# A change to a kernel

A Trainium2 kernel in raw Bass. Each change is traced through the code before it is run; then its result is given, and at the end why.

## The inputs

From the reference program:

~~~python
D_MODEL = 1024
BATCH = 1
SEQ = 256
DEPTH = 1
N_MIXERS = 2
EPS = 1e-5
CONV_WIDTH = 31
CONF_INNER = D_MODEL
SSM_EXPAND = 2
D_INNER = SSM_EXPAND * D_MODEL
SSM_HEAD_DIM = 64
SSM_HEADS = D_INNER // SSM_HEAD_DIM
SSM_GROUPS = 8
SSM_STATE = 128
SSM_CONV = 4
SSD_CHUNK = 128
SSM_CONV_DIM = D_INNER + 2 * SSM_GROUPS * SSM_STATE
SSM_IN_WIDTH = 2 * D_INNER + 2 * SSM_GROUPS * SSM_STATE + SSM_HEADS
N_EXPERTS = 32
TOP_K = 4
D_FF = D_MODEL
SWIGLU_LIMIT = 7.0
SWIGLU_ALPHA = 1.702
MOE_BLOCK = 256
kernel_name = 'hybrid_conformer_mamba2_moe_adaln'
~~~

The reference program's inputs, by name, type and shape:

~~~text
x: float32 [1, 256, 1024]
c: float32 [1, 1024]
ada_w: float32 [1, 1024, 6144]
ada_b: float32 [1, 6144]
mix_norm_g: float32 [1, 1024]
ffn_norm_g: float32 [1, 1024]
conf_pw1_w: float32 [1, 1024, 2048]
conf_pw1_b: float32 [1, 2048]
conf_dw_w: float32 [1, 31, 1024]
conf_dw_b: float32 [1, 1024]
conf_ln_g: float32 [1, 1024]
conf_ln_b: float32 [1, 1024]
conf_pw2_w: float32 [1, 1024, 1024]
conf_pw2_b: float32 [1, 1024]
ssm_in_w: float32 [0, 1024, 6176]
ssm_conv_w: float32 [0, 4, 4096]
ssm_conv_b: float32 [0, 4096]
ssm_dt_bias: float32 [0, 32]
ssm_a_log: float32 [0, 32]
ssm_d: float32 [0, 32]
ssm_norm_g: float32 [0, 2048]
ssm_out_w: float32 [0, 2048, 1024]
router_w: float32 [1, 1024, 32]
router_b: float32 [1, 32]
exp_w1: float32 [1, 32, 1024, 2048]
exp_b1: float32 [1, 32, 2048]
exp_w2: float32 [1, 32, 1024, 1024]
exp_b2: float32 [1, 32, 1024]
final_norm_g: float32 [1024]
~~~

## The kernel

This version passes the check below. Parts that the changes do not touch are left out, as marked.

~~~python
from contextlib import ExitStack
import concourse.bass as bass
from concourse import mybir
F32 = mybir.dt.float32
BF16 = mybir.dt.bfloat16
I32 = mybir.dt.int32
U32 = mybir.dt.uint32
ALU = mybir.AluOpType
ACT = mybir.ActivationFunctionType
AX = mybir.AxisListType
P = 128
EPS = 1e-5
# ... lines 13 to 26 stand in the diff
    TAPS = dw_w.shape[1]
    PAD = TAPS - 1
# ... lines 29 to 37 stand in the diff
    for t in range(KT):
        stream += [("pw1", t), ("ada", KT + 2 * t), ("ada", KT + 2 * t + 1)]
    stream += [("pw2", q) for q in range(4)]
# ... lines 41 to 47 stand in the diff
            return ctx.enter_context(nc.sbuf_tensor(name, shape, dt))
        def sem(name):
            return ctx.enter_context(nc.semaphore(name))
        ring = sb("ring", [P, RING, 2048])
        xT = sb("xT", [P, KT, T])
        hT = sb("hT", [P, KT, T])
        acc = sb("acc", [P, TT, D])
        arena = sb("arena", [P, KT * (PAD + T) + KT * T])
        upad = arena[:, 0:KT * (PAD + T)].rearrange("p (k s) -> p k s", k=KT)
        conv = arena[:, KT * (PAD + T):].rearrange("p (k s) -> p k s", k=KT)
        hsplit = arena[:, 0:3 * TT * D // 2].bitcast(BF16).rearrange("p (a t d) -> p a t d", a=3, t=TT)
        scratch = sb("scratch", [P, KT, T])
# ... lines 60 to 66 stand in the diff
        onehot = sb("onehot", [P, 2, TT, P])
        onehotT = sb("onehotT", [P, 2, TT, P])
        vrow = onehot[:, 0, 0, :]
# ... lines 70 to 80 stand in the diff
        a1 = sb("a1", [P, KT])
        a2 = sb("a2", [P, KT])
# ... lines 83 to 88 stand in the diff
        mean_of = sb("mean_of", [P, P])
# ... lines 90 to 96 stand in the diff
        gateT = logT
        logit = sb("logit", [P, TT, E])
# ... lines 99 to 106 left out
        hits, gates4 = (flat[:, at:at + TT * TOP_K * E].rearrange("p (t k e) -> p t k e", t=TT, k=TOP_K)
                        for at in (D, D + TT * TOP_K * E))
# ... lines 109 to 140 stand in the diff
        used = sem("chunks_used")
        s_const, s_const_v = sem("const_ready"), sem("const_v_ready")
        p_vec, p_dw, p_x, v_vec, v_dw = sem("vec_turned"), sem("dw_turned"), sem("x_turned"), sem("vcol_ready"), sem("dwcol_ready")
        v_xa, v_xv, s_sq, p_st, s_root, s_rstd = (sem(n) for n in
            ("xT_by_act", "xT_by_dve", "squares_ready", "stat_ready", "root_ready", "rstd_ready"))
        s_cact, s_cwide, s_b1f, s_acc_free = sem("cact_ready"), sem("cwide_ready"), sem("b1_split"), sem("acc_free")
# ... lines 147 to 154 left out
        s_negm, s_prob, s_mask, p_pos, s_tab = sem("negmax_ready"), sem("prob_ready"), sem("mask_ready"), sem("pos_done"), sem("tables_ready")
        s_gate, p_gT, s_gT, p_g2, s_b2g, p_b2, p_x2, s_x2c = (sem(n) for n in
            ("gate_ready", "gate_turned", "gateT_ready", "g2_spread", "b2g_ready", "b2_done", "x2_turned", "x2_copied"))
        dve = sem("vector_steps")
        pool_s = sem("gpsimd_steps")
        sel_ready, xg_done, xg_ready, oT_done, oT_ready = (sem(n) for n in
            ("select_ready", "gathered", "xg_ready", "onehot_turned", "onehotT_ready"))
        g_clamped, sig_ready, act_ready, aT_done, aT_ready = (sem(n) for n in
            ("g_clamped", "sigmoid_ready", "act_ready", "act_turned", "actT_ready"))
# ... lines 164 to 176 stand in the diff
                sp.dma_start(vrow[at:at + k, :], v.rearrange("(r b) -> r b", b=P)).then_inc(s_vec, 16)
            sp.dma_start(acc[:, :, :], x[0].rearrange("(t p) d -> p t d", p=P)).then_inc(s_x, 16)
# ... lines 179 to 192 left out
            for n, (what, k) in enumerate(stream):
# ... lines 194 to 196 left out
                if what == "ada":
                    src = ada_w[0, (k % KT) * P:(k % KT + 1) * P, k // KT * 2048:(k // KT + 1) * 2048]
                elif what == "pw1":
                    dst = dst.rearrange("p (h k n) -> p h k n", h=2, k=KT)
                    src = pw1_v[:, :, :, k * P:(k + 1) * P]
                else:
                    dst = dst.rearrange("p (k n) -> p k n", k=KT)
                    src = pw2_v[:, :, k * 256:(k + 1) * 256]
# ... lines 205 to 232 stand in the diff
            sp.wait_ge(s_out, 16 * TT)
        @block.gpsimd
        def _(pool):
            n = [0]
            def step(ins):
                n[0] += 1
                ins.then_inc(pool_s, 1)
# ... lines 240 to 243 left out
            pool.affine_select(out=ident[:, :], in_=ident[:, :], compare_op=ALU.not_equal, fill=1.0,
                               base=0, pattern=[[-1, P]], channel_multiplier=1).then_inc(s_const, 1)
            for r in range(2):
                pool.affine_select(out=pick[:, r, :], in_=pick[:, r, :], compare_op=ALU.not_equal, fill=1.0,
# ... lines 248 to 254 stand in the diff
            for b in range(4):
                t, d0 = b // 2, (b % 2) * 512
# ... lines 257 to 260 left out
        def _(a):
            n = [0]
            def step(ins):
                n[0] += 1
                ins.then_inc(act_s, 1)
                return n[0]
# ... lines 267 to 351 left out
            for t in range(TT):
                a.activation(prob[:, t, :], top[:, t, 0:TOP_K], ACT.Exp, bias=negm[:, t:t + 1],
                             accum_out=psum4[:, t:t + 1]).then_inc(s_prob, 1)
            for b in range(4):
                t, d0 = b // 2, (b % 2) * 512
                a.wait_ge(p_h2, b + 1)
# ... lines 358 to 400 stand in the diff
                             bias=eps[:, 0:1]).then_inc(s_fr, 1)
        @block.vector
        def _(v):
            n = [0]
            def step(ins):
                n[0] += 1
                ins.then_inc(dve, 1)
                return n[0]
            def link(ins):
                v.wait_ge(dve, step(ins))
            step(v.memset(ones_bf[:, :], 1.0))
            step(v.memset(mean_of[:, :], 1.0 / D))
            step(v.memset(slot[:, :, :], -1.0))
# ... lines 414 to 426 stand in the diff
            v.tensor_copy(dwcol[:, :], bank[1][:, 0:KT * TAPS]).then_inc(v_dw, 1)
            for b in range(2):
                v.wait_ge(p_x, b + 3)
                v.tensor_copy(xT[:, 4 + 2 * b:6 + 2 * b, :],
                              bank[4 + b][:, :].rearrange("p (k s) -> p k s", k=2)).then_inc(v_xv, 1)
# ... lines 432 to 513 left out
            for q in range(4):
                v.tensor_tensor(conv[:, 2 * q:2 * q + 2, :], conv[:, 2 * q:2 * q + 2, :],
                                over_tiles(rstd, 2), ALU.mult).then_inc(s_nrm, 1)
# ... lines 517 to 527 stand in the diff
            v.wait_ge(s_x2, KT)
            rstd_out(3)
            for q in range(4):
                v.tensor_tensor(hT[:, 2 * q:2 * q + 2, :], xT[:, 2 * q:2 * q + 2, :],
                                over_tiles(rstd, 2), ALU.mult).then_inc(s_n2, 1)
                k = 2 * q + 1
                v.wait_ge(s_n2, q + 1)
                v.tensor_scalar(hT[:, k, :], hT[:, k, :], a2[:, k:k + 1], modcol[:, 1, 8 + k:9 + k],
# ... lines 536 to 542 stand in the diff
            v.wait_ge(p_log2, 1)
            link(v.tensor_copy(logit[:, :, :], bank[7][:, 0:TT * E].rearrange("p (t e) -> p t e", t=TT)))
# ... lines 545 to 547 left out
            v.tensor_scalar(negm[:, :], top[:, :, 0], -1.0, None, ALU.mult).then_inc(s_negm, 1)
# ... lines 549 to 567 left out
            v.tensor_reduce(gate[:, :, 1:E + 1], gates4[:, :, :, :].rearrange("p t k e -> p t e k"), AX.X,
                            ALU.add).then_inc(s_gate, 1)
            v.wait_ge(p_pos, 1)
# ... lines 571 to 596 stand in the diff
                v.wait_ge(s_hi, b + 1)
                if b >= 2:
                    v.wait_ge(s_lo, b - 1)
                v.tensor_tensor(rest[b % 2], bank[1 + b][:, :], hsplit[:, 0, t, d0:d0 + 512], ALU.subtract
                                ).then_inc(s_rest, 1)
                take_b2(b)
# ... lines 603 to 689 stand in the diff
                v.reciprocal(frstd[:, t:t + 1], fin[:, t:t + 1]).then_inc(s_ff, 1)
                v.wait_ge(s_ff, t + 1)
                v.scalar_tensor_tensor(out=acc[:, t, :], in0=acc[:, t, :], scalar=frstd[:, t:t + 1], in1=fng,
                                       op0=ALU.mult, op1=ALU.mult).then_inc(s_fin, 1)
# ... lines 694 to 700 stand in the diff
            for k in range(KT):
                ins = tr(bank[1][:, k * TAPS:(k + 1) * TAPS], dwrow[:, k * P:(k + 1) * P], ident[0:TAPS, 0:TAPS])
# ... lines 703 to 834 left out
            pe.wait_ge(s_b2g, 1)
            for b in range(4):
# ... lines 837 to 949 stand in the diff
def kernel(**inputs):
# ... lines 951 to 963 left out
~~~

## The check

Each version is built for the chip and then run in the instruction-level simulator with its race detector on. The run must end, and the outputs must be finite and agree with the reference within bounds. A version can fail by a data race, a semaphore race, a deadlock, NaN or inf, wrong values, a read of memory that it has not written, or a refusal by the build. The simulator fills memory that was never written with NaN and refuses most reads of bytes that still belong to an earlier tile. The race detector takes semaphore waits and drains, with what follows from them, as order. Queue order serves between TensorE's matmuls and transposes, except in the row-tile case below; on another engine it does not order a compute instruction's write after an earlier compute instruction's read, whatever the distance. It also counts as data races, when nothing orders them, two engines on one PSUM bank and 32-partition quadrant, reads included; two matmuls from different row tiles of one tiling mode into one bank and quadrant; and two Pool instructions in which different Q7 cores both read or both write the same 16 partitions, the cores being counted from each operand's start partition. A wait on an engine's compute instruction covers its earlier compute instructions. Most reads of SBUF or PSUM bytes last written under another tensor's name are refused, padding included.

## Change 1, to the kernel above

~~~diff
--- before.py
+++ after.py
@@ -13,14 +13,14 @@
 LIMIT = 7.0
 ALPHA = 1.702
 TOP_K = 4
-SLOTS = 64
-RING = 16
-UNROLL = 4
+NARROW = 64
+WIDE = 128
+RING = 12
+UNROLL = 2
 PE_TAPS = 6
 DIAGS = 2 * PE_TAPS
 def build_trunk(nc, x, c, ada_w, ada_b, mix_g, ffn_g, pw1_w, pw1_b, dw_w, dw_b, ln_g, ln_b,
-                pw2_w, pw2_b, router_w, router_b, exp_w1, exp_b1, exp_w2, exp_b2, final_g, out,
-                capacity=SLOTS):
+                pw2_w, pw2_b, router_w, router_b, exp_w1, exp_b1, exp_w2, exp_b2, final_g, out):
     T, D = x.shape[1], x.shape[2]
     E = router_w.shape[2]
     F = exp_w2.shape[2]
@@ -29,9 +29,7 @@
     KT = D // P
     TT = T // P
     H = F // 2
-    NB = T // SLOTS
-    CAND = E * (NB - 1)
-    EXTRA = 16
+    EXTRA = 8
     NCH = 12
     GROUPS = 3
     stream = [("ada", k) for k in range(KT)]
@@ -41,7 +39,7 @@
     number = {what: n for n, what in enumerate(stream)}
     CH_EXP = len(stream)
     ITEMS = E + EXTRA
-    assert CAND == 96 and E == 32 and T == 256 and D == 1024 and (UNROLL * NCH) % RING == 0
+    assert E == 32 and T == 2 * WIDE and D == 1024 and NCH == RING and CH_EXP % RING == 0
     ctx = ExitStack()
     with ctx:
         def sb(name, shape, dt=F32):
@@ -60,7 +58,7 @@
         flat = scratch[:, :, :].rearrange("p k s -> p (k s)")
         diag = flat[:, 0:DIAGS * P].rearrange("p (n c) -> p n c", n=DIAGS)
         convb = flat[:, DIAGS * P:DIAGS * P + T]
-        g_lim, u_lim, sig, act = (flat[:, n * H:(n + 1) * H] for n in range(4))
+        g_lim, u_lim = ([flat[:, (2 * n + h) * H:(2 * n + h + 1) * H] for h in range(2)] for n in range(2))
         b2g = flat[0:E, 0:D]
         rest = [flat[:, (2 + n) * H:(3 + n) * H] for n in range(2)]
         glu = sb("glu", [P, 2, T])
@@ -70,11 +68,12 @@
         root, rstd = (onehotT[:, n, :, :].rearrange("p t c -> p (t c)") for n in range(2))
         vcol = sb("vcol", [P, 120])
         dwcol = sb("dwcol", [P, KT * TAPS])
-        xg = sb("xg", [P, 2, KT, SLOTS])
-        dwrow = xg[:, :, :, :].rearrange("p a k s -> p (a k s)")[0:TAPS, :]
-        actT = sb("actT", [P, 4, P])
-        modrow = actT[:, :, :].rearrange("p q c -> p (q c)")
-        ysb = sb("ysb", [P, H])
+        xg = sb("xg", [P, 2, KT, WIDE])
+        dwrow = xg[:, :, :, :].rearrange("p a k s -> p (a k s)")[0:TAPS, 0:D]
+        act = sb("act", [P, F])
+        actT = sb("actT", [P, 8, P])
+        modrow = actT[:, 0:4, :].rearrange("p q c -> p (q c)")
+        ysb = sb("ysb", [P, 2, H])
         cact = sb("cact", [P, KT])
         cwide = sb("cwide", [P, KT, 32])
         modcol = sb("modcol", [P, GROUPS, 16])
@@ -83,6 +82,7 @@
         g1b = sb("g1b", [P, KT])
         b1s = sb("b1s", [3 * E, 2 * F], BF16)
         g2half = sb("g2half", [P, H])
+        g2full = sb("g2full", [P, D])
         rw = sb("rw", [P, KT, E])
         rb = sb("rb", [E, 1])
         ident = sb("ident", [P, P])
@@ -90,7 +90,8 @@
         ones_bf = sb("ones_bf", [P, P], BF16)
         before = sb("before", [P, P], BF16)
         pick = sb("pick", [P, 2, P])
-        iota_s = sb("iota_s", [P, 2, SLOTS])
+        iota_n = sb("iota_n", [P, 2, NARROW])
+        iota_w = sb("iota_w", [P, WIDE])
         iota_e = sb("iota_e", [P, E])
         eps = sb("eps", [P, 1])
         logT = sb("logT", [E, T])
@@ -109,32 +110,31 @@
         mask = sb("mask", [P, TT, E])
         mask_bf = sb("mask_bf", [P, TT, E], BF16)
         most = sb("most", [P, 1])
-        flag = sb("flag", [P, 1], I32)
+        over = sb("over", [P, E])
+        wide = sb("wide", [P, E + 2], I32)
+        extras = sb("extras", [P, 1], I32)
         slot = sb("slot", [P, TT, ITEMS + 1])
         gate = sb("gate", [P, TT, ITEMS + 1])
         bsel = sb("bsel", [3 * E, ITEMS + 1], BF16)
-        onehot_bf = sb("onehot_bf", [P, 2, TT, SLOTS], BF16)
-        bias_of = sb("bias_of", [3 * E, 2, SLOTS], BF16)
+        onehot_bf = sb("onehot_bf", [P, 2, TT, WIDE], BF16)
+        bias_of = sb("bias_of", [3 * E, 2, WIDE], BF16)
         ssq = sb("ssq", [P, TT])
         fin = sb("fin", [P, TT])
         frstd = sb("frstd", [P, TT])
-        m3 = glu[:, :, CAND:CAND + CAND // 2].bitcast(BF16)
-        t3 = glu[:, :, 0:CAND].rearrange("p t (b e) -> p t b e", e=E)
-        t3T = cwide[0:CAND, :, :].rearrange("p k c -> p (k c)")
-        thr = sb("thr", [CAND, 1])
-        filled = sb("filled", [CAND, 1])
-        filled_bf = sb("filled_bf", [CAND, 1], BF16)
-        rank = g1b[0:CAND, 0:1]
-        take = sb("take", [CAND, EXTRA])
-        take_bf = a1[0:CAND, :].bitcast(BF16)
-        rep = glu[0:CAND, 0, 160:160 + CAND // 2].bitcast(BF16).rearrange("p (b e) -> p b e", e=E)
-        ecol = glu[0:CAND, 1, 160:160 + E]
-        enum = g1b[0:CAND, 1:2]
-        eidx = modcol[0:1, 0, :].bitcast(I32)
+        filled = sb("filled", [E, 1])
+        filled_bf = sb("filled_bf", [E, 1], BF16)
+        rank = sb("rank", [E, 1])
+        take = sb("take", [E, EXTRA])
+        take_bf = sb("take_bf", [E, EXTRA], BF16)
+        rep3 = sb("rep3", [E, 3, E], BF16)
+        enum = sb("enum", [E, 1])
+        picked = sb("picked", [E, E])
+        eidx = sb("eidx", [1, EXTRA], I32)
+        t2 = sb("t2", [P, TT, E])
+        t2T = sb("t2T", [E, T])
         fng = xT[:, 0:4, :].rearrange("p k s -> p (k s)")
         bank = [ctx.enter_context(nc.psum_tensor(f"bank{n}", [P, 512], F32)) for n in range(8)]
-        G_PS, U_PS, Y_PS, X_PS, A_PS, O_PS = bank[0:6]
-        S_PS = bank[6:8]
+        S_PS = [bank[6:8], bank[4:6]]
         s_x, s_vec, s_dw, s_b1 = sem("x_in"), sem("vec_in"), sem("dw_in"), sem("b1_in")
         s_rw, s_g2b, s_fng, s_out = sem("rw_in"), sem("late_in"), sem("fng_in"), sem("out_done")
         landed = [sem(f"landed{n}") for n in range(RING)]
@@ -164,13 +164,21 @@
         y_ready, sc_done, acc_done, u_clamped, mid_act = (sem(n) for n in
             ("y_ready", "scattered", "accumulated", "u_clamped", "glu_product"))
         x_p, x_v, x_sp = sem("extra_pe"), sem("extra_dve"), sem("extra_experts")
-        s_ssq, s_fr, s_fin, s_ff = sem("sumsq_ready"), sem("final_root"), sem("final_scaled"), sem("final_rstd")
+        s_sum, s_ssq, s_fr, s_fin, s_ff = sem("sum_ready"), sem("sumsq_ready"), sem("final_root"), sem("final_scaled"), sem("final_rstd")
         block = ctx.enter_context(nc.Block())
         C0, MG, FG, PB1, DB, LG, LB, PB2, AB = 0, 8, 16, 24, 40, 48, 56, 64, 72
         def w_slot(n):
             return ring[:, n % RING, :]
         def chunk_in(n):
             return landed[n % RING], 16 * (n // RING + 1)
+        def widths(eng, it):
+            return [eng.value_load(wide[0:1, bass.ds(it * UNROLL + j, 1)], min_val=0, max_val=1)
+                    for j in range(UNROLL + 2)]
+        def either(eng, is_wide, emit):
+            with eng.If(is_wide > 0):
+                emit(True)
+            with eng.Else():
+                emit(False)
         @block.sync
         def _(sp):
             def row(v, at, k):
@@ -205,28 +213,25 @@
                 sp.dma_start(dst, src).then_inc(landed[n % RING], 16)
             w1_rows = exp_w1[0].rearrange("e (k p) n -> e k p n", p=P)
             w2_rows = exp_w2[0].rearrange("e (q a p) n -> e q p a n", p=P, a=2)
-            def expert(it, j, e):
+            def expert(i, e):
                 for q in range(NCH):
-                    n = CH_EXP + j * NCH + q
-                    sp.wait_ge(used, it * (UNROLL * NCH) + (n - RING + 1))
+                    sp.wait_ge(used, i * NCH + (CH_EXP + q - RING + 1))
                     if q < KT:
-                        sp.dma_start(w_slot(n), w1_rows[bass.ds(e, 1), q, :, :].rearrange("e p n -> (e p) n")
-                                     ).then_inc(landed[n % RING], 16)
+                        dst = w_slot(q)
+                        src = w1_rows[bass.ds(e, 1), q, :, :].rearrange("e p n -> (e p) n")
                     else:
-                        sp.dma_start(w_slot(n).rearrange("p (a n) -> p a n", a=2),
-                                     w2_rows[bass.ds(e, 1), q - KT, :, :, :].rearrange("e p a n -> (e p) a n")
-                                     ).then_inc(landed[n % RING], 16)
-            with sp.Fori(0, E // UNROLL) as it:
-                for j in range(UNROLL):
-                    expert(it, j, it * UNROLL + j)
+                        dst = w_slot(q).rearrange("p (a n) -> p a n", a=2)
+                        src = w2_rows[bass.ds(e, 1), q - KT, :, :, :].rearrange("e p a n -> (e p) a n")
+                    sp.dma_start(dst, src).then_inc(landed[q], 16)
+            with sp.Fori(0, E) as e:
+                expert(e, e)
             sp.wait_ge(s_tab, 1)
-            more = sp.value_load(flag[0:1, 0:1], min_val=0, max_val=1)
+            more = sp.value_load(extras[0:1, 0:1], min_val=0, max_val=EXTRA)
             with sp.If(more > 0):
                 sp.wait_ge(x_sp, 1)
-                with sp.Fori(E // UNROLL, ITEMS // UNROLL) as it:
-                    for j in range(UNROLL):
-                        e = sp.value_load(eidx[0:1, bass.ds(it * UNROLL + (j - E), 1)], min_val=0, max_val=E - 1)
-                        expert(it, j, e)
+                with sp.Fori(0, more) as i:
+                    e = sp.value_load(eidx[0:1, bass.ds(i, 1)], min_val=0, max_val=E - 1)
+                    expert(i + E, e)
             for t in range(TT):
                 sp.wait_ge(s_fin, t + 1)
                 sp.dma_start(out[0, t * P:(t + 1) * P, :], acc[:, t, :]).then_inc(s_out, 16)
@@ -248,7 +253,9 @@
                                    base=-(64 + 32 * r), pattern=[[0, P]], channel_multiplier=1).then_inc(s_const, 1)
             pool.affine_select(out=before[:, :], in_=before[:, :], compare_op=ALU.is_gt, fill=0.0,
                                base=0, pattern=[[1, P]], channel_multiplier=-1).then_inc(s_const, 1)
-            pool.iota(iota_s[:, :, :], pattern=[[0, 2], [1, SLOTS]], base=0, channel_multiplier=0,
+            pool.iota(iota_w[:, :], pattern=[[1, WIDE]], base=0, channel_multiplier=0,
+                      allow_small_or_imprecise_dtypes=True).then_inc(s_const, 1)
+            pool.iota(iota_n[:, :, :], pattern=[[0, 2], [1, NARROW]], base=0, channel_multiplier=0,
                       allow_small_or_imprecise_dtypes=True).then_inc(s_const, 1)
             pool.iota(iota_e[:, :], pattern=[[1, E]], base=0, channel_multiplier=0,
                       allow_small_or_imprecise_dtypes=True).then_inc(s_const, 1)
@@ -358,43 +365,56 @@
                 a.activation(hsplit[:, 0, t, d0:d0 + 512], bank[1 + b][:, :], ACT.Copy).then_inc(s_hi, 1)
                 a.wait_ge(s_rest, b + 1)
                 a.activation(hsplit[:, 1, t, d0:d0 + 512], rest[b % 2], ACT.Copy).then_inc(s_mid, 1)
-            def xg_out(cnt, b):
+            def xg_out(cnt, b, w):
                 a.wait_ge(xg_done, cnt)
-                a.activation(xg[:, b, :, :], X_PS[:, :].rearrange("p (k s) -> p k s", k=KT),
-                             ACT.Copy).then_inc(xg_ready, 1)
+                if w:
+                    a.activation(xg[:, b, 0:4, :], bank[4][:, :].rearrange("p (k s) -> p k s", k=4), ACT.Copy)
+                    a.activation(xg[:, b, 4:8, :], bank[5][:, :].rearrange("p (k s) -> p k s", k=4),
+                                 ACT.Copy).then_inc(xg_ready, 1)
+                else:
+                    a.activation(xg[:, b, :, 0:NARROW], bank[4][:, :].rearrange("p (k s) -> p k s", k=KT),
+                                 ACT.Copy).then_inc(xg_ready, 1)
             def oT_out(cnt, b):
                 a.wait_ge(oT_done, cnt)
-                a.activation(onehotT[:, b, :, :], O_PS[:, 0:TT * P].rearrange("p (t s) -> p t s", t=TT),
+                a.activation(onehotT[:, b, :, :], bank[6][:, 0:TT * P].rearrange("p (t s) -> p t s", t=TT),
                              ACT.Copy).then_inc(oT_ready, 1)
-            def item(it, j, extra):
-                i = it * UNROLL
-                a.wait_ge(g_clamped, i + (j + 1))
-                a.activation(sig, g_lim, ACT.Sigmoid, scale=ALPHA).then_inc(sig_ready, 1)
-                xg_out(i + (j + 2 + extra), (j + 1) % 2)
-                oT_out(i + (j + 2 + extra), (j + 1) % 2)
-                a.wait_ge(aT_done, i + (j + 1))
-                a.activation(actT[:, :, :], A_PS[:, :].rearrange("p (q s) -> p q s", q=4),
-                             ACT.Copy).then_inc(aT_ready, 1)
-            xg_out(1, 0)
+            def sigmoids(i2, w):
+                c = H if w else H // 2
+                for h in range(2):
+                    a.wait_ge(g_clamped, i2 + (h + 1))
+                    a.activation(act[:, h * c:(h + 1) * c], g_lim[h][:, 0:c], ACT.Sigmoid,
+                                 scale=ALPHA).then_inc(sig_ready, 1)
+            def actT_out(i2, w):
+                q = 4 if w else 2
+                for h in range(2):
+                    a.wait_ge(aT_done, i2 + (h + 1))
+                    a.activation(actT[:, q * h:q * h + q, :],
+                                 bank[5 - h][:, 0:q * P].rearrange("p (q s) -> p q s", q=q),
+                                 ACT.Copy).then_inc(aT_ready, 1)
+            def item(it, j, ws):
+                i, i2 = it * UNROLL, it * (2 * UNROLL) + 2 * j
+                either(a, ws[j + 1], lambda w: sigmoids(i2, w))
+                either(a, ws[j + 2], lambda w: xg_out(i + (j + 2), 1 - j, w))
+                oT_out(i + (j + 2), 1 - j)
+                either(a, ws[j + 1], lambda w: actT_out(i2, w))
+            a.wait_ge(s_tab, 1)
+            w0 = a.value_load(wide[0:1, 1:2], min_val=0, max_val=1)
             oT_out(1, 0)
+            either(a, w0, lambda w: xg_out(1, 0, w))
             with a.Fori(0, E // UNROLL) as it:
+                ws = widths(a, it)
                 for j in range(UNROLL):
-                    item(it, j, 0)
-            a.wait_ge(s_tab, 1)
-            more = a.value_load(flag[0:1, 0:1], min_val=0, max_val=1)
-            def square_sums(count):
-                for t in range(TT):
-                    a.wait_ge(acc_done, 2 * count + 2 + t)
-                    a.activation(ring[:, t, 0:D], acc[:, t, :], ACT.Square, accum_out=ssq[:, t:t + 1]).then_inc(s_ssq, 1)
+                    item(it, j, ws)
+            more = a.value_load(extras[0:1, 0:1], min_val=0, max_val=EXTRA)
             with a.If(more > 0):
-                xg_out(E + 2, 0)
-                oT_out(E + 2, 0)
-                with a.Fori(E // UNROLL, ITEMS // UNROLL) as it:
-                    for j in range(UNROLL):
-                        item(it, j, 1)
-                square_sums(ITEMS)
-            with a.Else():
-                square_sums(E)
+                with a.Fori(0, more) as i:
+                    oT_out(i + (E + 2), 0)
+                    xg_out(i + (E + 2), 0, True)
+                    sigmoids(i * 2 + 2 * E, True)
+                    actT_out(i * 2 + 2 * E, True)
+            for t in range(TT):
+                a.wait_ge(s_sum, t + 1)
+                a.activation(ring[:, t, 0:D], acc[:, t, :], ACT.Square, accum_out=ssq[:, t:t + 1]).then_inc(s_ssq, 1)
             for t in range(TT):
                 a.wait_ge(s_ssq, t + 1)
                 a.activation(fin[:, t:t + 1], ssq[:, t:t + 1], ACT.Sqrt, scale=1.0 / D,
@@ -414,13 +434,12 @@
             step(v.memset(gate[:, :, :], 0.0))
             step(v.memset(bsel[:, :], 0.0))
             step(v.memset(upad[:, :, 0:PAD], 0.0))
-            v.memset(ysb[:, :], 0.0).then_inc(y_ready, 1)
-            for b in range(NB - 1):
-                step(v.memset(thr[E * b:E * b + E, :], float(capacity * (b + 1))))
+            v.memset(ysb[:, :, :], 0.0).then_inc(y_ready, 1)
+            step(v.memset(wide[:, :], 0))
             v.memset(eps[:, :], EPS).then_inc(s_const_v, 1)
             v.wait_ge(dve, n[0])
             v.wait_ge(s_const_v, 1)
-            v.wait_ge(s_const, 6)
+            v.wait_ge(s_const, 7)
             for b in range(3):
                 step(v.tensor_copy(bsel[E * b:E * b + E, 0:E], ident[0:E, 0:E]))
             v.wait_ge(p_dw, 1)
@@ -517,11 +536,11 @@
             v.wait_ge(p_g2, 1)
             v.wait_ge(s_g2b, 32)
             for r in range(2):
-                step(v.tensor_tensor(acc[:, 0, r * H:(r + 1) * H], bank[6 + r][:, :],
+                step(v.tensor_tensor(g2full[:, r * H:(r + 1) * H], bank[6 + r][:, :],
                                      acc[:, 0, r * H:(r + 1) * H], ALU.add))
             v.wait_ge(dve, n[0])
             for r in range(2):
-                step(v.tensor_copy(g2half[64 * r:64 * r + 64, :], acc[64 * r:64 * r + 64, 0, r * H:(r + 1) * H]))
+                step(v.tensor_copy(g2half[64 * r:64 * r + 64, :], g2full[64 * r:64 * r + 64, r * H:(r + 1) * H]))
             for m in range(KT):
                 v.wait_ge(s_y2, m + 1)
                 v.tensor_tensor(xT[:, m, :], xT[:, m, :], glu[:, m % 2, :], ALU.add).then_inc(s_x2, 1)
@@ -536,7 +555,7 @@
                                 ALU.mult, ALU.add).then_inc(s_h2, 1)
             v.wait_ge(s_n2, 4)
             step(v.memset(onehotT[:, 1, :, :], 0.0))
-            v.tensor_tensor(b2g, acc[0:E, 1, :], acc[0:E, 0, :], ALU.mult).then_inc(s_b2g, 1)
+            v.tensor_tensor(b2g, acc[0:E, 1, :], g2full[0:E, :], ALU.mult).then_inc(s_b2g, 1)
             v.wait_ge(p_log, 1)
             v.wait_ge(s_rw, 32)
             v.tensor_scalar(logT[:, :], bank[6][0:E, 0:T], rb[:, 0:1], None, ALU.add).then_inc(s_logT, 1)
@@ -571,26 +590,31 @@
             link(v.scalar_tensor_tensor(out=slot[:, :, 0:E], in0=bank[0][:, 0:TT * E].rearrange("p (t e) -> p t e", t=TT),
                                         scalar=1.0, in1=mask[:, :, :], op0=ALU.add, op1=ALU.mult))
             link(v.tensor_scalar(slot[:, :, 0:E], slot[:, :, 0:E], -1.0, None, ALU.add))
-            link(v.tensor_reduce(most[:, :], bank[0][:, TT * E:TT * E + E], AX.X, ALU.max))
-            v.tensor_scalar(flag[:, :], most[:, :], float(capacity), None, ALU.is_gt).then_inc(s_tab, 1)
-            def select(i, b, need):
-                if need is not None:
-                    v.wait_ge(used, need)
+            counts = bank[0][:, TT * E:TT * E + E]
+            step(v.tensor_scalar(wide[:, 1:E + 1], counts, float(NARROW), None, ALU.is_gt))
+            link(v.tensor_scalar(over[:, :], counts, float(WIDE), None, ALU.is_gt))
+            link(v.tensor_reduce(most[:, :], over[:, :], AX.X, ALU.add))
+            v.tensor_copy(extras[:, :], most[:, :]).then_inc(s_tab, 1)
+            v.wait_ge(s_tab, 1)
+            def select(i, b, w):
+                iota = iota_w[:, :] if w else iota_n[:, :, :].rearrange("p a s -> p (a s)")
+                m = WIDE if w else NARROW
                 for t in range(TT):
-                    v.tensor_scalar(onehot[:, b, t, :], iota_s[:, :, :].rearrange("p a s -> p (a s)"),
-                                    slot[:, t, bass.ds(i, 1)], None, ALU.is_equal).then_inc(sel_ready, 1)
-                    v.tensor_scalar(onehot_bf[:, b, t, :], iota_s[:, 0, :],
-                                    slot[:, t, bass.ds(i, 1)], None, ALU.is_equal).then_inc(sel_ready, 1)
-                v.tensor_copy(bias_of[:, b, :], bsel[:, bass.ds(i, 1)].to_broadcast([3 * E, SLOTS])
+                    v.tensor_scalar(onehot[:, b, t, :], iota, slot[:, t, bass.ds(i, 1)], None,
+                                    ALU.is_equal).then_inc(sel_ready, 1)
+                    v.tensor_scalar(onehot_bf[:, b, t, 0:m], iota[:, 0:m], slot[:, t, bass.ds(i, 1)], None,
+                                    ALU.is_equal).then_inc(sel_ready, 1)
+                v.tensor_copy(bias_of[:, b, 0:m], bsel[:, bass.ds(i, 1)].to_broadcast([3 * E, m])
                               ).then_inc(sel_ready, 1)
-            select(0, 0, None)
+            w0 = v.value_load(wide[0:1, 1:2], min_val=0, max_val=1)
+            either(v, w0, lambda w: select(0, 0, w))
             v.wait_ge(p_gT, 1)
             v.tensor_copy(gateT[:, :], bank[5][0:E, 0:T]).then_inc(s_gT, 1)
             def take_b2(b):
                 t, d0 = b // 2, (b % 2) * 512
                 v.wait_ge(p_b2, b + 1)
                 v.wait_ge(s_x2c, b + 1)
-                ins = v.tensor_tensor(acc[:, t, d0:d0 + 512], acc[:, t, d0:d0 + 512], S_PS[b % 2][:, :], ALU.add)
+                ins = v.tensor_tensor(acc[:, t, d0:d0 + 512], acc[:, t, d0:d0 + 512], bank[6 + b % 2][:, :], ALU.add)
                 ins.then_inc(s_b2r if b < 3 else acc_done, 1)
             for b in range(4):
                 t, d0 = b // 2, (b % 2) * 512
@@ -603,87 +627,101 @@
             def accumulate(i2, i, t):
                 v.wait_ge(sc_done, i2 + t + 1)
                 for r in range(2):
-                    ins = v.scalar_tensor_tensor(out=acc[:, t, r * H:(r + 1) * H], in0=S_PS[r][:, :],
+                    ins = v.scalar_tensor_tensor(out=acc[:, t, r * H:(r + 1) * H], in0=S_PS[t][r][:, :],
                                                  scalar=gate[:, t, bass.ds(i, 1)],
                                                  in1=acc[:, t, r * H:(r + 1) * H], op0=ALU.mult, op1=ALU.add)
                 ins.then_inc(acc_done, 1)
-            def item(it, j):
-                i = it * UNROLL
+            def activations(i2, w):
+                c = H if w else H // 2
+                for h in range(2):
+                    g_ps, u_ps = (bank[2 * h + n][:, :] if w else bank[n][:, h * c:(h + 1) * c] for n in range(2))
+                    v.tensor_scalar(g_lim[h][:, 0:c], g_ps, LIMIT, None, ALU.min).then_inc(g_clamped, 1)
+                    v.tensor_scalar(u_lim[h][:, 0:c], u_ps, LIMIT, -LIMIT, ALU.min, ALU.max).then_inc(u_clamped, 1)
+                for h in range(2):
+                    v.wait_ge(u_clamped, i2 + (h + 1))
+                    v.wait_ge(g_clamped, i2 + (h + 1))
+                    v.scalar_tensor_tensor(out=u_lim[h][:, 0:c], in0=u_lim[h][:, 0:c], scalar=1.0,
+                                           in1=g_lim[h][:, 0:c], op0=ALU.add, op1=ALU.mult).then_inc(mid_act, 1)
+                for h in range(2):
+                    v.wait_ge(mid_act, i2 + (h + 1))
+                    v.wait_ge(sig_ready, i2 + (h + 1))
+                    v.tensor_tensor(act[:, h * c:(h + 1) * c], act[:, h * c:(h + 1) * c], u_lim[h][:, 0:c],
+                                    ALU.mult).then_inc(act_ready, 1)
+            def y_out(w):
+                if w:
+                    v.tensor_tensor(ysb[:, 0, :], bank[2][:, :], g2full[:, 0:H], ALU.mult)
+                    v.tensor_tensor(ysb[:, 1, :], bank[3][:, :], g2full[:, H:], ALU.mult).then_inc(y_ready, 1)
+                else:
+                    v.tensor_tensor(ysb[:, 0, :], bank[2][:, :], g2half[:, :], ALU.mult).then_inc(y_ready, 1)
+            def item(it, j, ws):
+                i, i2 = it * UNROLL, it * (2 * UNROLL) + 2 * j
                 ch = it * (UNROLL * NCH) + (CH_EXP + NCH * j)
-                select(i + (j + 1), (j + 1) % 2, ch - 4)
+                v.wait_ge(used, ch - 4)
+                either(v, ws[j + 2], lambda w: select(i + (j + 1), 1 - j, w))
+                for t in range(TT):
+                    accumulate(i2, i + j, t)
                 v.wait_ge(used, ch + KT)
-                v.tensor_scalar(g_lim, G_PS[:, :], LIMIT, None, ALU.min).then_inc(g_clamped, 1)
-                v.tensor_scalar(u_lim, U_PS[:, :], LIMIT, -LIMIT, ALU.min, ALU.max).then_inc(u_clamped, 1)
-                v.wait_ge(u_clamped, i + (j + 1))
-                v.wait_ge(g_clamped, i + (j + 1))
-                v.scalar_tensor_tensor(out=u_lim, in0=u_lim, scalar=1.0, in1=g_lim, op0=ALU.add,
-                                       op1=ALU.mult).then_inc(mid_act, 1)
-                v.wait_ge(mid_act, i + (j + 1))
-                v.wait_ge(sig_ready, i + (j + 1))
-                v.tensor_tensor(act, u_lim, sig, ALU.mult).then_inc(act_ready, 1)
-                for t in range(TT):
-                    accumulate(it * (2 * UNROLL) + 2 * j, i + j, t)
+                either(v, ws[j + 1], lambda w: activations(i2, w))
                 v.wait_ge(used, ch + NCH)
-                v.tensor_tensor(ysb[:, :], Y_PS[:, :], g2half[:, :], ALU.mult).then_inc(y_ready, 1)
+                either(v, ws[j + 1], y_out)
             v.wait_ge(dve, n[0])
             v.wait_ge(acc_done, 1)
             with v.Fori(0, E // UNROLL) as it:
+                ws = widths(v, it)
                 for j in range(UNROLL):
-                    item(it, j)
-            v.wait_ge(s_tab, 1)
-            more = v.value_load(flag[0:1, 0:1], min_val=0, max_val=1)
-            def last(count):
-                for t in range(TT):
-                    accumulate(2 * count, count, t)
+                    item(it, j, ws)
+            for t in range(TT):
+                accumulate(2 * E, E, t)
+            more = v.value_load(extras[0:1, 0:1], min_val=0, max_val=EXTRA)
             with v.If(more > 0):
                 k = [0]
                 def xlink(ins):
                     k[0] += 1
                     ins.then_inc(x_v, 1)
                     v.wait_ge(x_v, k[0])
-                v.wait_ge(xg_ready, E + 1)
-                v.wait_ge(oT_ready, E + 1)
-                xlink(v.tensor_copy(m3[:, :, :].rearrange("p t (b e) -> p t b e", e=E),
-                                    mask_bf[:, :, :].unsqueeze(2).to_broadcast([P, TT, NB - 1, E])))
+                v.wait_ge(y_ready, E + 1)
+                xlink(v.tensor_copy(rep3[:, :, :], ident[0:E, 0:E].unsqueeze(1).to_broadcast([E, 3, E])))
                 v.wait_ge(x_p, 1)
-                xlink(v.tensor_tensor(filled[:, :], X_PS[0:CAND, 0:1], thr[:, :], ALU.is_gt))
+                xlink(v.tensor_scalar(filled[:, :], bank[0][0:E, 0:1], float(WIDE), None, ALU.is_gt))
                 xlink(v.tensor_copy(filled_bf[:, :], filled[:, :]))
                 v.wait_ge(x_p, 2)
-                xlink(v.tensor_copy(rank[:, :], X_PS[0:CAND, 0:1]))
-                xlink(v.tensor_scalar(take[:, :], iota_e[0:CAND, 0:EXTRA], rank[:, 0:1], filled[:, 0:1],
+                xlink(v.tensor_copy(rank[:, :], bank[1][0:E, 0:1]))
+                xlink(v.tensor_scalar(take[:, :], iota_e[0:E, 0:EXTRA], rank[:, 0:1], filled[:, 0:1],
                                       ALU.is_equal, ALU.mult))
                 xlink(v.tensor_copy(take_bf[:, :], take[:, :]))
-                xlink(v.tensor_copy(rep[:, :, :], bsel[:, 0:E].unsqueeze(1).to_broadcast([CAND, 3, E])))
-                xlink(v.tensor_tensor(ecol, bsel[:, 0:E], iota_e[0:CAND, :], ALU.mult))
-                xlink(v.tensor_reduce(enum[:, :], ecol, AX.X, ALU.add))
+                xlink(v.tensor_tensor(picked[:, :], ident[0:E, 0:E], iota_e[0:E, :], ALU.mult))
+                xlink(v.tensor_reduce(enum[:, :], picked[:, :], AX.X, ALU.add))
                 v.wait_ge(x_p, 3)
-                xlink(v.tensor_copy(bsel[:, E:E + EXTRA], X_PS[0:CAND, 0:EXTRA]))
+                xlink(v.tensor_copy(bsel[:, E:E + EXTRA], bank[2][0:3 * E, 0:EXTRA]))
                 v.wait_ge(x_p, 4)
-                v.tensor_copy(eidx, O_PS[0:1, 0:EXTRA]).then_inc(x_sp, 1)
+                v.tensor_copy(eidx[:, :], bank[3][0:1, 0:EXTRA]).then_inc(x_sp, 1)
                 v.wait_ge(x_sp, 1)
-                for b in range(NB - 1):
-                    xlink(v.tensor_scalar(t3[:, :, b, :], slot[:, :, 0:E], float(1 - capacity * (b + 1)), None,
-                                          ALU.add))
+                xlink(v.tensor_scalar(t2[:, :, :], slot[:, :, 0:E], float(1 - WIDE), None, ALU.add))
                 v.wait_ge(x_p, 5)
-                xlink(v.tensor_copy(t3T, O_PS[0:CAND, 0:T]))
+                xlink(v.tensor_copy(t2T[:, :], bank[0][0:E, 0:T]))
                 v.wait_ge(x_p, 6)
                 xlink(v.tensor_scalar(slot[:, :, E:E + EXTRA],
-                                      X_PS[:, 0:TT * EXTRA].rearrange("p (t s) -> p t s", t=TT), -1.0, None,
+                                      bank[1][:, 0:TT * EXTRA].rearrange("p (t s) -> p t s", t=TT), -1.0, None,
                                       ALU.add))
-                xlink(v.tensor_copy(t3[:, :, :, :], gate[:, :, 1:E + 1].unsqueeze(2)
-                                    .to_broadcast([P, TT, NB - 1, E])))
                 v.wait_ge(x_p, 7)
-                xlink(v.tensor_copy(t3T, O_PS[0:CAND, 0:T]))
+                xlink(v.tensor_copy(t2T[:, :], bank[0][0:E, 0:T]))
                 v.wait_ge(x_p, 8)
                 xlink(v.tensor_copy(gate[:, :, E + 1:E + 1 + EXTRA],
-                                    X_PS[:, 0:TT * EXTRA].rearrange("p (t s) -> p t s", t=TT)))
-                select(E, 0, CH_EXP + E * NCH - 4)
-                with v.Fori(E // UNROLL, ITEMS // UNROLL) as it:
-                    for j in range(UNROLL):
-                        item(it, j)
-                last(ITEMS)
+                                    bank[1][:, 0:TT * EXTRA].rearrange("p (t s) -> p t s", t=TT)))
+                with v.Fori(0, more) as i:
+                    v.wait_ge(acc_done, i * 2 + (2 * E + 1))
+                    select(i + E, 0, True)
+                    v.wait_ge(used, i * NCH + (CH_EXP + E * NCH + KT))
+                    activations(i * 2 + 2 * E, True)
+                    v.wait_ge(used, i * NCH + (CH_EXP + E * NCH + NCH))
+                    y_out(True)
+                    for t in range(TT):
+                        accumulate(i * 2 + (2 * E + 2), i + (E + 1), t)
+                    v.wait_ge(acc_done, i * 2 + (2 * E + 5))
             with v.Else():
-                last(E)
+                v.wait_ge(acc_done, 2 * E + 3)
+            for t in range(TT):
+                v.tensor_copy(most[:, :], eps[:, :]).then_inc(s_sum, 1)
             v.wait_ge(s_fng, 16)
             for t in range(TT):
                 v.wait_ge(s_fr, t + 1)
@@ -694,7 +732,7 @@
         @block.tensor
         def _(pe):
             mm, tr = pe.matmul, pe.transpose
-            pe.wait_ge(s_const, 6)
+            pe.wait_ge(s_const, 7)
             pe.wait_ge(s_vec, 16 * 9)
             tr(bank[0][:, 0:120], vrow[0:120, :], ident[0:120, 0:120]).then_inc(p_vec, 1)
             pe.wait_ge(s_dw, 16)
@@ -837,113 +875,146 @@
                 t, d0 = b // 2, (b % 2) * 512
                 if b >= 2:
                     pe.wait_ge(s_b2r, b - 1)
-                mm(S_PS[b % 2][:, :], gateT[:, t * P:(t + 1) * P], b2g[:, d0:d0 + 512],
+                mm(bank[6 + b % 2][:, :], gateT[:, t * P:(t + 1) * P], b2g[:, d0:d0 + 512],
                    start=True, stop=True).then_inc(p_b2, 1)
             def turn_onehot(b):
                 for t in range(TT):
-                    ins = tr(O_PS[:, t * P:(t + 1) * P], onehot[:, b, t, :], ident[:, :])
+                    ins = tr(bank[6][:, t * P:(t + 1) * P], onehot[:, b, t, :], ident[:, :])
                 ins.then_inc(oT_done, 1)
-            def gather(b, selected):
-                pe.wait_ge(sel_ready, selected)
+            def gather(b, w):
+                m = WIDE if w else NARROW
+                per = 512 // m
                 for k in range(KT):
                     for part in range(3):
                         for t in range(TT):
-                            ins = mm(X_PS[:, k * SLOTS:(k + 1) * SLOTS], hsplit[:, part, t, k * P:(k + 1) * P],
-                                     onehot_bf[:, b, t, :], start=(part == 0 and t == 0),
-                                     stop=(part == 2 and t == TT - 1))
+                            ins = mm(bank[4 + k // per][:, k % per * m:(k % per + 1) * m],
+                                     hsplit[:, part, t, k * P:(k + 1) * P], onehot_bf[:, b, t, 0:m],
+                                     start=(part == 0 and t == 0), stop=(part == 2 and t == TT - 1))
                 ins.then_inc(xg_done, 1)
-            def scatter(b, t):
-                for r in range(2):
-                    ins = mm(S_PS[r][:, :], onehotT[64 * r:64 * r + 64, b, t, :], ysb[64 * r:64 * r + 64, :],
-                             start=True, stop=True)
-                ins.then_inc(sc_done, 1)
-            def item(it, j, extra):
-                i, b = it * UNROLL, j % 2
-                def arrived(q):
-                    n = CH_EXP + j * NCH + q
-                    pe.wait_ge(landed[n % RING], it * (16 * UNROLL * NCH // RING) + 16 * (n // RING + 1))
-                    return w_slot(n)
-                pe.wait_ge(xg_ready, i + (j + 1 + extra))
-                for bk, c0 in ((G_PS, 0), (U_PS, F)):
+            def scatter(b, w):
+                for t in range(TT):
+                    for r in range(2):
+                        if w:
+                            ins = mm(S_PS[t][r][:, :], onehotT[:, b, t, :], ysb[:, r, :], start=True, stop=True)
+                        else:
+                            ins = mm(S_PS[t][r][:, :], onehotT[64 * r:64 * r + 64, b, t, :],
+                                     ysb[64 * r:64 * r + 64, 0, :], start=True, stop=True)
+                    ins.then_inc(sc_done, 1)
+            def arrived(i, q):
+                pe.wait_ge(landed[q], i * 16 + 16 * (CH_EXP // RING + 1))
+                return w_slot(q)
+            def up_bias(b, w):
+                for n in range(2):
                     for h in range(2):
-                        mm(bk[64 * h:64 * h + 64, :], bias_of[:, b, :], b1s[:, c0 + h * H:c0 + (h + 1) * H],
+                        m, dst = (WIDE, bank[2 * h + n][:, :]) if w else (NARROW, bank[n][64 * h:64 * h + 64, :])
+                        mm(dst, bias_of[:, b, 0:m], b1s[:, n * F + h * H:n * F + (h + 1) * H],
                            start=True, stop=False)
-                for k in range(KT):
-                    w = arrived(k)
-                    for bk, c0 in ((G_PS, 0), (U_PS, F)):
+            def up(i, b, w, ks):
+                for k in ks:
+                    wk = arrived(i, k)
+                    for n in range(2):
                         for h in range(2):
-                            ins = mm(bk[64 * h:64 * h + 64, :], xg[:, b, k, :], w[:, c0 + h * H:c0 + (h + 1) * H],
+                            m, dst = (WIDE, bank[2 * h + n][:, :]) if w else (NARROW, bank[n][64 * h:64 * h + 64, :])
+                            ins = mm(dst, xg[:, b, k, 0:m], wk[:, n * F + h * H:n * F + (h + 1) * H],
                                      start=False, stop=(k == KT - 1))
                     ins.then_inc(used, 1)
-                pe.wait_ge(oT_ready, i + (j + 1 + extra))
-                pe.wait_ge(y_ready, i + (j + 1))
-                pe.wait_ge(acc_done, it * (2 * UNROLL) + (2 * j + 1))
-                scatter(1 - b, 0)
-                gather(1 - b, it * (5 * UNROLL) + 5 * (j + 2 + extra))
-                pe.wait_ge(acc_done, it * (2 * UNROLL) + (2 * j + 2))
-                scatter(1 - b, 1)
+            def down(i, i2, w):
+                q = 4 if w else 2
+                for h in range(2):
+                    pe.wait_ge(act_ready, i2 + (h + 1))
+                    for n in range(q):
+                        ins = tr(bank[5 - h][:, n * P:(n + 1) * P], act[:, (h * q + n) * P:(h * q + n + 1) * P],
+                                 ident[:, :])
+                    ins.then_inc(aT_done, 1)
+                pe.wait_ge(aT_ready, i2 + 1)
+                for f in range(KT):
+                    if f == q:
+                        pe.wait_ge(aT_ready, i2 + 2)
+                    wk = arrived(i, KT + f // 2) if f % 2 == 0 else wk
+                    for r in range(2):
+                        if w:
+                            dst, lhsT = bank[2 + r][:, :], actT[:, f, :]
+                        else:
+                            dst, lhsT = bank[2][64 * r:64 * r + 64, :], actT[:, f % 4, 64 * (f // 4):64 * (f // 4) + 64]
+                        ins = mm(dst, lhsT, wk[:, f % 2 * D + r * H:f % 2 * D + (r + 1) * H],
+                                 start=(f == 0), stop=(f == KT - 1))
+                    if f % 2:
+                        ins.then_inc(used, 1)
+            def item(it, j, ws):
+                i, i2, b = it * UNROLL, it * (2 * UNROLL) + 2 * j, j
+                i = i + j
+                pe.wait_ge(xg_ready, i + 1)
+                pe.wait_ge(oT_ready, i + 1)
+                def first(w):
+                    if w:
+                        pe.wait_ge(y_ready, i + 1)
+                    up_bias(b, w)
+                    up(i, b, w, range(2))
+                either(pe, ws[j + 1], first)
+                pe.wait_ge(y_ready, i + 1)
+                pe.wait_ge(acc_done, i2 + 1)
+                either(pe, ws[j], lambda w: scatter(1 - b, w))
+                either(pe, ws[j + 1], lambda w: up(i, b, w, range(2, KT)))
+                pe.wait_ge(sel_ready, i * 5 + 10)
+                pe.wait_ge(acc_done, i2 + 3)
+                either(pe, ws[j + 2], lambda w: gather(1 - b, w))
                 turn_onehot(1 - b)
-                pe.wait_ge(act_ready, i + (j + 1))
-                for q in range(4):
-                    ins = tr(A_PS[:, q * P:(q + 1) * P], act[:, q * P:(q + 1) * P], ident[:, :])
-                ins.then_inc(aT_done, 1)
-                pe.wait_ge(aT_ready, i + (j + 1))
-                for q in range(4):
-                    w = arrived(KT + q)
-                    for f in (2 * q, 2 * q + 1):
-                        for r in range(2):
-                            ins = mm(Y_PS[64 * r:64 * r + 64, :], actT[:, f % 4, 64 * (f // 4):64 * (f // 4) + 64],
-                                     w[:, (f % 2) * D + r * H:(f % 2) * D + (r + 1) * H],
-                                     start=(f == 0), stop=(f == 7))
-                    ins.then_inc(used, 1)
-            def scatter_last(count, extra):
-                pe.wait_ge(oT_ready, count + 1 + extra)
-                pe.wait_ge(y_ready, count + 1)
-                for t in range(TT):
-                    pe.wait_ge(acc_done, 2 * count + 1 + t)
-                    scatter(1, t)
+                pe.wait_ge(xg_ready, i + 2)
+                either(pe, ws[j + 1], lambda w: down(i, i2, w))
+            pe.wait_ge(s_tab, 1)
+            w0 = pe.value_load(wide[0:1, 1:2], min_val=0, max_val=1)
             pe.wait_ge(sel_ready, 5)
+            pe.wait_ge(acc_done, 1)
             turn_onehot(0)
             pe.wait_ge(s_lo, 4)
-            gather(0, 5)
+            either(pe, w0, lambda w: gather(0, w))
             with pe.Fori(0, E // UNROLL) as it:
+                ws = widths(pe, it)
                 for j in range(UNROLL):
-                    item(it, j, 0)
-            pe.wait_ge(s_tab, 1)
-            more = pe.value_load(flag[0:1, 0:1], min_val=0, max_val=1)
+                    item(it, j, ws)
+            wl = pe.value_load(wide[0:1, E:E + 1], min_val=0, max_val=1)
+            pe.wait_ge(y_ready, E + 1)
+            pe.wait_ge(oT_ready, E + 1)
+            pe.wait_ge(xg_ready, E + 1)
+            pe.wait_ge(acc_done, 2 * E + 1)
+            either(pe, wl, lambda w: scatter(1, w))
+            more = pe.value_load(extras[0:1, 0:1], min_val=0, max_val=EXTRA)
             with pe.If(more > 0):
                 pe.wait_ge(x_v, 1)
                 for t in range(TT):
-                    ins = mm(X_PS[0:CAND, 0:1], m3[:, t, :], ones_bf[:, 0:1], start=(t == 0), stop=(t == TT - 1))
+                    ins = mm(bank[0][0:E, 0:1], mask_bf[:, t, :], ones_bf[:, 0:1], start=(t == 0), stop=(t == TT - 1))
                 ins.then_inc(x_p, 1)
                 pe.wait_ge(x_v, 3)
-                mm(X_PS[0:CAND, 0:1], before[0:CAND, 0:CAND], filled_bf[:, :], start=True, stop=True).then_inc(x_p, 1)
-                pe.wait_ge(x_v, 7)
-                mm(X_PS[0:CAND, 0:EXTRA], rep[:, :, :].rearrange("p b e -> p (b e)"), take_bf[:, :],
+                mm(bank[1][0:E, 0:1], before[0:E, 0:E], filled_bf[:, :], start=True, stop=True).then_inc(x_p, 1)
+                pe.wait_ge(x_v, 6)
+                mm(bank[2][0:3 * E, 0:EXTRA], rep3[:, :, :].rearrange("p b e -> p (b e)"), take_bf[:, :],
                    start=True, stop=True).then_inc(x_p, 1)
-                pe.wait_ge(x_v, 9)
-                mm(O_PS[0:1, 0:EXTRA], enum[:, :], take[:, :], start=True, stop=True).then_inc(x_p, 1)
-                for turned, stored in ((13, 14), (16, 17)):
+                pe.wait_ge(x_v, 8)
+                mm(bank[3][0:1, 0:EXTRA], enum[:, :], take[:, :], start=True, stop=True).then_inc(x_p, 1)
+                for turned, src in ((10, t2[:, :, :]), (12, gate[:, :, 1:E + 1])):
                     pe.wait_ge(x_v, turned)
                     for t in range(TT):
-                        ins = tr(O_PS[0:CAND, t * P:(t + 1) * P], t3[:, t, :, :].rearrange("p b e -> p (b e)"),
-                                 ident[:, :])
+                        ins = tr(bank[0][0:E, t * P:(t + 1) * P], src[:, t, :], ident[:, :])
                     ins.then_inc(x_p, 1)
-                    pe.wait_ge(x_v, stored)
+                    pe.wait_ge(x_v, turned + 1)
                     for t in range(TT):
-                        ins = mm(X_PS[:, t * EXTRA:(t + 1) * EXTRA], t3T[:, t * P:(t + 1) * P], take[:, :],
+                        ins = mm(bank[1][:, t * EXTRA:(t + 1) * EXTRA], t2T[:, t * P:(t + 1) * P], take[:, :],
                                  start=True, stop=True)
                     ins.then_inc(x_p, 1)
-                pe.wait_ge(x_v, 18)
-                pe.wait_ge(sel_ready, 5 * (E + 2))
-                turn_onehot(0)
-                gather(0, 5 * (E + 2))
-                with pe.Fori(E // UNROLL, ITEMS // UNROLL) as it:
-                    for j in range(UNROLL):
-                        item(it, j, 1)
-                scatter_last(ITEMS, 1)
-            with pe.Else():
-                scatter_last(E, 0)
+                pe.wait_ge(x_v, 14)
+                with pe.Fori(0, more) as i:
+                    pe.wait_ge(sel_ready, i * 5 + 5 * (E + 2))
+                    pe.wait_ge(acc_done, i * 2 + (2 * E + 3))
+                    turn_onehot(0)
+                    gather(0, True)
+                    pe.wait_ge(xg_ready, i + (E + 2))
+                    pe.wait_ge(y_ready, i + (E + 1))
+                    up_bias(0, True)
+                    up(i + E, 0, True, range(KT))
+                    down(i + E, i * 2 + 2 * E, True)
+                    pe.wait_ge(y_ready, i + (E + 2))
+                    pe.wait_ge(oT_ready, i + (E + 2))
+                    scatter(0, True)
 _INS = ["x", "c", "ada_w", "ada_b", "mix_norm_g", "ffn_norm_g", "conf_pw1_w", "conf_pw1_b", "conf_dw_w",
         "conf_dw_b", "conf_ln_g", "conf_ln_b", "conf_pw2_w", "conf_pw2_b", "router_w", "router_b",
         "exp_w1", "exp_b1", "exp_w2", "exp_b2", "final_norm_g"]
~~~

### Trace

1. The hunks in order.
- Constants: `NARROW`=64, `WIDE`=128, `RING` 16→12, `UNROLL` 4→2, `EXTRA` 16→8.
- SBUF: `g_lim`/`u_lim` become two halves each in `scratch`. `xg`, `actT`, `ysb`, `onehot_bf` and `bias_of` grow. New as tensors of their own are, among others, `act`, `g2full`, `iota_w`, `wide`, `over`, `extras`, `rank`, `take_bf`, `enum`, `eidx`, `t2`, `t2T`, `picked` and `rep3`.
- PSUM: scatter for t=0 uses banks 6,7 and for t=1 banks 4,5.
- SP: one expert per `Fori` trip. Pool: one more iota.
- ACT, DVE, PE: branches per expert width, a new item order, a one-item extra loop, and the new semaphore `s_sum`.

2. Ring arithmetic. The stream has 8 + 8*3 + 4 = 36 chunks, so `CH_EXP % RING` is 0. SP waits `used` >= 12i+36+q-11, which is chunk n-12 consumed. PE waits `landed[q]` >= 16i+64; chunk 36+12i+q is that slot's (4+i)th fill. At i=31 both sides give 560. `up` increments `used` 8 times and `down` 4 times in either width. The stream's own ring wait stands in left-out lines.

3. Constants. Pool increments `s_const` 1+2+1+1+1+1 = 7 times, and both waiters ask for 7. `wide` has 34 columns; `widths` reaches 30+3 = 33. Columns 0 and 33 keep the memset zero. `link` on `over`, then `s_tab`, covers the `wide` write, and ACT, PE and DVE all wait `s_tab` before `value_load`. `extras` is the instruction that carries `s_tab`.

4. Can `select` overwrite something live? It waits `used, ch - 4`, where item i-1's last up matmul is done. Buffer 1-j then has no reader left: its gather and transpose ran in item i-2 and its bias matmul in i-1. It gives 5 increments, and PE waits 5i+10: 10 at i=0, and 165 at i=31 against 33*5. Closed.

5. Banks through one item. `first` writes 0,1 in narrow; in wide it also writes 2,3, after `y_ready, i + 1`, so the previous Y read is over. Previous activations were read before `act_ready`, which PE awaited in `down`. Scatter writes 6,7,4,5; bank 6's ACT reader is closed by `oT_ready, i + 1`, bank 4/5's by `xg_ready` and by the earlier `aT_ready` waits, and DVE's by `acc_done, i2 + 1`. Initially `acc_done` is 1, from `take_b2(3)`; after item 0 it is 3.

6. Gather and turn write 4,5 and 6 after `acc_done, i2 + 3`, which the two accumulates of this item produce. Then `xg_ready, i + 2` precedes the transposes into banks 5 and 4. ACT reads bank 6 for `oT_out` meanwhile, a different bank. Y goes to banks 2,3 only after both `act_ready` counts, which follow every read of G and U. No two engines meet in a bank. The open up accumulation sits in banks 0–3, which scatter leaves alone. Narrow scatter's two row tiles go to different banks.

7. Does the new order cycle? DVE: select, accumulate (needs scatter), activations (needs up), Y (needs down). PE: up 0–1, scatter, up 2–7, gather (needs select and accumulate), turn, xg wait, down. ACT: sigmoids, xg, oT, actT. PE's xg wait needs ACT past the sigmoids, which need DVE's clamps, which need `used` ch+8, already given. At i=0 `y_ready` is 1 from the memset and `onehotT[1]` is zero; both are there. No cycle.

8. SBUF reuse. `act` is rewritten by the sigmoid after ACT itself waited `aT_done` for the old transposes. `u_lim` is read last at `act_ready`, and the next write follows a `used` wait that PE reaches only after it. `ysb` is rewritten after `used, ch + NCH`, behind the scatter. `onehotT[1-j]` is rewritten after `oT_done`, behind scatter(1-b). `g_lim[1]` overlays `b2g` and `u_lim` overlays `rest`; the b2 matmuls and `s_lo` lie before PE's first gather. `acc` is read after `sc_done`, whose matmuls waited for the earlier `acc_done`.

9. Layout. Narrow `act` has 256 columns per half. Transposes (2h+n) fill `actT` 0..3, with `act`'s rows 64–127, which become columns 64–127 there, holding F's upper half, which `f % 4` and `f // 4` match; f=2 waits for the second half. In wide, f indexes 0..7 and waits at 4. `xg` reads stay inside the written columns. Gathers in wide put 4 k per bank; each group closes before the next clears the bits.

10. Extra branch. At most 7 experts exceed 128, as counts sum to 1024, so `EXTRA`=8 suffices. `x_v` steps: rep3 1, filled_bf 3, take_bf 6, enum 8, bsel 9, t2 10, t2T 11, slot 12, t2T 13, gate 14. PE waits 1, 3, 6, 8, 10, 11, 12, 13, 14. `slot` becomes slot-128, or -1 when nothing is taken. The first extra has `sel_ready` 170, `oT_done` 34, `y_ready` 33 then 34, and `sc_done` 67 after 66. `acc_done` 67 is both the PE wait and the present count; 69 ends the trip. All agree.

11. Space. The ring drops 32 KiB per partition. Growth is about 4 for `xg`, 4 `act`, 2 `actT`, 2 `ysb`, 4 `g2full` and some 3 for small tiles, so the net falls. Operands: `ysb` takes one PSUM and one SBUF input; pointer scalars are fp32 pairs; matmul dtypes pair up.

12. The ending. `most` is written twice by `v.tensor_copy(most[:, :], eps[:, :])` with no wait between. Is that a race? No one reads it afterwards, and its earlier reader is behind `s_tab`. The check names a write after an earlier read as unordered on such an engine; two writes are not named. The Trainium skill's VectorE page says the next op normally starts only once the pipe is empty, while warning that this does not secure a read. This stays open as a risk. `s_sum` itself comes after `acc_done` 2E+3 or the last extra's wait, so ACT's squares see finished `acc` and a ring that PE has left.

13. Weighing. No counter, bank or buffer was found wrong. The riskiest new access is scatter into banks 4,5, shared with gather and transposes; `pe.wait_ge(acc_done, i2 + 3)` and `pe.wait_ge(xg_ready, i + 2)` close it. The double write of `most`, and left-out lines that could depend on the old ring depth, remain as doubt. The forecast is a pass.

Verdict before the run: it passes the check (chance of passing: 73 in 100).

### Result

The version failed with a data race.

~~~text
RaceCondition: Single-core race (core 0)
WRITE(most) without proper synchronization with prior op WRITE(most) which is DVE instruction #950, but this WRITE is only synchronized with DVE instructions through #949.
Prior Instruction I-1967 : DVE TensorCopy out=[dt.float32@most_set:[[1, 128], [1, 1]]] in=[dt.float32@eps_set:[[1, 128], [1, 1]]]  update:S[sum_ready]++1
Current Instruction I-1968 : DVE TensorCopy out=[dt.float32@most_set:[[1, 128], [1, 1]]] in=[dt.float32@eps_set:[[1, 128], [1, 1]]]  update:S[sum_ready]++1
~~~

## Why change 1 failed

Another version passed the same check. Against the failing version:

~~~diff
--- before.py
+++ after.py
@@ -413,7 +413,7 @@
                     sigmoids(i * 2 + 2 * E, True)
                     actT_out(i * 2 + 2 * E, True)
             for t in range(TT):
-                a.wait_ge(s_sum, t + 1)
+                a.wait_ge(s_sum, 1)
                 a.activation(ring[:, t, 0:D], acc[:, t, :], ACT.Square, accum_out=ssq[:, t:t + 1]).then_inc(s_ssq, 1)
             for t in range(TT):
                 a.wait_ge(s_ssq, t + 1)
@@ -720,8 +720,7 @@
                     v.wait_ge(acc_done, i * 2 + (2 * E + 5))
             with v.Else():
                 v.wait_ge(acc_done, 2 * E + 3)
-            for t in range(TT):
-                v.tensor_copy(most[:, :], eps[:, :]).then_inc(s_sum, 1)
+            v.tensor_copy(most[:, :], eps[:, :]).then_inc(s_sum, 1)
             v.wait_ge(s_fng, 16)
             for t in range(TT):
                 v.wait_ge(s_fr, t + 1)
~~~

The message names two `v.tensor_copy(most[:, :], eps[:, :]).then_inc(s_sum, 1)`, I-1967 and I-1968. They are the two trips of `for t in range(TT):` with TT = 2, and each writes the same `[128, 1]` tile. The first is DVE #950. The second is ordered only through #949, because DVE never waits on `s_sum` between them; only ACT does.

The rule comes from the check as described, and the message applies it: waits and drains give order, while queue order serves between TensorE's matmuls and transposes, except in the row-tile case. Two overlapping DVE writes therefore need a wait or an explicit drain between them.

The repair keeps one copy and changes ACT's wait from `t + 1` to `1`. Without that second edit, the wait for 2 would never be met. It cures the race, since the second write is gone. It costs no order: the surviving copy still follows `v.wait_ge(acc_done, 2 * E + 3)`, or in the extra branch the wait ending `2 * E + 5`, which cover both tiles of `acc`.

Only the checker objects. Both copies store the same `eps` value and nothing reads `most` afterwards, so either landing order leaves the same bytes. The code settles this; the chip was not run.

The trace in hindsight. Step 12 went wrong. It quoted the exact pair and saw "no wait between", then excused it with "two writes are not named". The check's text names a write after an earlier read only as a further case on engines other than TensorE. Its general rule is that waits and drains are order and that queue order serves between TensorE's matmuls and transposes, except in the row-tile case. The step never applied that rule to two DVE writes of one tile. Unrolling the loop and looking for a `v.wait_ge(s_sum, 1)` would have shown the race before the run. It also leaned on the pipeline drain of the VectorE page, which is no drain instruction or wait in the program. Step 13 then kept the pair as mere doubt, although it occurs on every run.

A smaller slip is in step 8: `b2g` is `flat[0:E, 0:D]`, so it lies under both halves of `g_lim`, not only `g_lim[1]`. The closing argument there is unaffected. The other counts checked, such as 560, 165, 170 and 67, hold.

To carry over. When a change adds a dummy VectorE instruction in a loop only to raise a semaphore, check its output tile as well: under this check two VectorE writes to the same bytes need a wait or an explicit drain between them, even if the values are equal and unread.
